# A change to a kernel

A Trainium2 kernel in raw Bass. Each change is traced through the code before it is run; then its result is given, and at the end why.

## The inputs

From the reference program:

~~~python
D_MODEL = 1024
BATCH = 1
SEQ = 256
DEPTH = 2
EPS = 1e-6
ROPE_THETA = 10000.0
D_FF = 2816
CONV_K = 4
BLOCK = 128
D_MIX = 2 * D_MODEL
SSD_WIDTH = D_MIX // 2
SSD_HEAD_DIM = 64
SSD_HEADS = SSD_WIDTH // SSD_HEAD_DIM
SSD_GROUPS = 2
SSD_STATE = 128
SSD_CONV_DIM = SSD_WIDTH + 2 * SSD_GROUPS * SSD_STATE
SSD_CHUNK = 128
ML_WIDTH = D_MIX - SSD_WIDTH
ML_HEADS = 4
ML_V_DIM = ML_WIDTH // ML_HEADS
ML_QK_DIM = ML_V_DIM // 2
ML_CHUNK = 128
HY_SPLITS = (SSD_WIDTH, SSD_CONV_DIM, SSD_HEADS, ML_HEADS * ML_QK_DIM, ML_HEADS * ML_QK_DIM,
             ML_WIDTH, ML_WIDTH, ML_HEADS, ML_HEADS)
HY_IN = sum(HY_SPLITS)
ATT_HEAD_DIM = 64
ATT_HEADS = D_MODEL // ATT_HEAD_DIM
IDX_HEADS = ATT_HEADS // 2
IDX_DIM = ATT_HEAD_DIM
TOPK_MAX = 256
SA_SPLITS = (ATT_HEADS * ATT_HEAD_DIM, ATT_HEAD_DIM, ATT_HEAD_DIM, IDX_HEADS * IDX_DIM, IDX_DIM, IDX_HEADS)
SA_IN = sum(SA_SPLITS)
N_EVEN = (DEPTH + 1) // 2
N_ODD = DEPTH // 2
GRID_W = 64
NA_HEADS = 8
NA_HEAD_DIM = 64
def setup_inputs(seed=0):
    out = dict(first_inputs(seed))
    for name, value in second_inputs(seed + 1).items():
        if name != "x":
            out[name + "_2"] = value
    return out
def setup_inputs(seed=0):
    import zlib
    import numpy as np
    out = dict(_drawn_inputs(seed))
    spreads = {}
    factors = {'hy_conv_b': 2.89,
     'hy_d_skip': 3.611,
     'hy_igate_bias': 64.0,
     'hy_mlstm_norm': 3.438,
     'sa_q_norm': 8.0,
     'sa_k_norm': 8.0,
     'na_q_norm_2': 8.0,
     'na_k_norm_2': 8.0,
     'na_rpb_2': 5.971,
     'gla_gf_up_2': 2.669,
     'gla_gf_bias_2': 22.546,
     'gla_gb_bias_2': 43.04,
     'gla_out_norm_2': 3.886,
     'mla_cq_norm_2': 8.0,
     'mla_ckv_norm_2': 8.0,
     'mla_q_norm_2': 8.0,
     'mla_k_norm_2': 8.0,
     'ffn2_norm_2': 2.696,
     'gla_gb_up_2': 8.0}
    for name, (base, spread) in spreads.items():
        noise = np.random.default_rng([zlib.crc32(name.encode()), seed]).standard_normal(out[name].shape)
        drawn = base * np.exp(spread * noise) if base else spread * noise
        out[name] = __import__('jax').numpy.asarray(drawn.astype(out[name].dtype))
    for name, factor in factors.items():
        out[name] = (out[name] * factor).astype(out[name].dtype)
    return out
~~~

## The kernel

This version passes the check below. Parts that the changes do not touch are left out, as marked.

~~~python
from contextlib import ExitStack
import concourse.bass as bass
import numpy as np
from concourse import mybir
F32 = mybir.dt.float32
F32R = mybir.dt.float32r
BF16 = mybir.dt.bfloat16
I32 = mybir.dt.int32
ALU = mybir.AluOpType
ACT = mybir.ActivationFunctionType
AX = mybir.AxisListType
P = 128
S = 256
TT = S // P
D = 1024
KD = D // P
FF = 2816
DEPTH = 2
EPS = 1e-6
NEG = -1e30
TAKEN_KEY = -3e38
# ... lines 22 to 25 left out
COLS = 256
# ... lines 27 to 34 left out
ML_H = 4
# ... lines 36 to 46 left out
SA_H, SA_IH, SA_D = 16, 8, 64
SA_IN = SA_H * SA_D + 2 * SA_D + SA_IH * SA_D + SA_D + SA_IH
SA_K, SA_V, SA_QI = 1024, 1088, 1152
SA_KI, SA_WI = SA_QI + SA_IH * SA_D, SA_QI + SA_IH * SA_D + SA_D
SA_TILES = (4, 5, 6, 0, 1, 2, 3)
SA_W = [min(COLS, SA_IN - i * COLS) for i in SA_TILES]
SA_ROW = P + S
# ... lines 54 to 59 left out
MLA_H, MLA_NOPE, MLA_R, MLA_DV = 4, 128, 64, 128
# ... lines 61 to 68 left out
G_CW, G_CB, G_SSD, G_ML, G_GLA, G_CQ, G_CKV = 96, 144, 156, 164, 172, 174, 178
# ... lines 70 to 75 left out
C_ID, C_CAUS_T, C_INV = 0, 128, 256
# ... lines 77 to 86 left out
def constants():
# ... lines 88 to 99 left out
    for at, m in ((C_LE, i <= j), (C_GT, i > j), (C_GE, i >= j), (C_LT, i < j)):
        c[:, at:at + P] = same & m
    half = MLA_R // 2
# ... lines 103 to 111 left out
        self.at = {}
    def __call__(self, sem, n=1):
        self.at[sem.name] = self.at.get(sem.name, 0) + n
# ... lines 115 to 117 left out
        self.next, self.uses, self.filled = 0, [0] * 4, [0] * 4
    def take(self, by_piece=False):
        b = self.next
        self.next = (b + 1) % 4
        self.uses[b] += 1
        self.filled[b] += not by_piece
        return b
class Thread:
    def __init__(self, e, step):
        self.e, self.step = e, step
        self.see, self.banks, self.piece = Tally(), Banks(), 0
    def link(self, ins):
        ins.then_inc(self.step, 1)
        self.e.wait_ge(self.step, self.see(self.step))
    def done(self, ins, sem):
        ins.then_inc(sem, 1)
        self.e.wait_ge(sem, self.see(sem))
def two_blocks(nc, A, out):
    with ExitStack() as ctx:
        def sb(name, shape, dt=F32, where=ctx):
            return where.enter_context(nc.sbuf_tensor(name, shape, dt))
        def sem(name):
            return ctx.enter_context(nc.semaphore(name))
        xT = sb("xT", [P, KD, S])
        hT = sb("hT", [P, 2, KD, S], F32R)
# ... lines 143 to 146 left out
        parts = (part_hi, part_lo)
# ... lines 148 to 154 left out
        gated_room = ctx.enter_context(nc.sbuf_tensor("gated_room", [P, 2048], F32))
# ... lines 156 to 165 left out
        squares = sb("squares", [P, 2048])
# ... lines 167 to 173 left out
        stat = sb("stat", [P, 4, 32])
# ... lines 175 to 177 left out
        acc = ctx.enter_context(nc.psum_tensor("acc", [P, 4, 512], F32))
        bank = ctx.enter_context(nc.psum_tensor("bank", [P, 4, 512], F32))
# ... lines 180 to 186 left out
        ctx.enter_context(nc.sbuf_tensor("later_room", [P, TT * SSD_W + ML_H * S], F32))
# ... lines 188 to 219 left out
        with ExitStack() as m:
# ... lines 221 to 224 left out
            with ExitStack() as g:
                sa = sb("sa", [P, TT, SA_IN], where=g)
                sa_kd = sb("sa_kd", [P, TT, 2, P], where=g)
                sa_qT = sb("sa_qT", [P, 8, S], where=g)
                sa_kT = sb("sa_kT", [P, 1, S], where=g)
                sa_qiT = sb("sa_qiT", [P, 4, S], where=g)
                sa_kiT = sb("sa_kiT", [P, 1, S], where=g)
                sa_sc = sb("sa_sc", [P, SA_ROW], where=g)
                sa_m8 = sb("sa_m8", [P, TT, 8], where=g)
                sa_bias = sb("sa_bias", [P, SA_ROW], F32R, where=g)
                sa_ident = sb("sa_ident", [P, P], F32R, where=g)
                sa_index = sb("sa_index", [P, SA_IH, SA_ROW], where=g)
# ... lines 237 to 243 stand in the diff
            z = sb("z", [P, TT, Z_IN], where=m)
            mix = sb("mix", [P, TT, D], where=m)
            gt = sb("gt", [P, TT, D], where=m)
# ... lines 247 to 274 left out
            a_in = squares[:, 1024:2048].rearrange("p (h a n) -> p h a n", h=GLA_H, a=TT)
# ... lines 276 to 282 left out
        x_in = [sem(f"x_in{i}") for i in range(2)]
        sa_score, sa_max, sa_exp, sa_norm = sem("sa_score_full"), sem("sa_max_ready"), sem("sa_exp_ready"), sem("sa_norm_ready")
        sa_flip, sa_flipped, sa_value = sem("sa_flip_full"), sem("sa_flipped"), sem("sa_value_full")
# ... lines 286 to 291 stand in the diff
            sem("na_flip_full"), sem("na_flipped"), sem("na_value_full"), sem("na_out_hi"), sem("na_out_lo"))
        na_src, mla_src, c_squares, c_roots = sem("na_src"), sem("mla_src"), sem("c_squares"), sem("c_roots")
        gl_in, gl_log, gl_decays = sem("gl_in"), sem("gl_log"), sem("gl_decays")
# ... lines 295 to 317 left out
        norm_src, squares_ready = sem("norm_src"), sem("squares_ready")
        flip_src = sem("flip_src")
# ... lines 320 to 324 left out
        ident = const[:, C_ID:C_ID + P]
# ... lines 326 to 344 left out
        def claim(t, by_piece=False):
# ... lines 346 to 370 left out
        def split_hi(t, n, i=None):
            if n < len(PIECES):
                size = PIECES[n]
                t.e.wait_ge(raw_in[n % SLOTS], later(16 * (n // SLOTS + 1), i, 16 * LOOP // SLOTS))
                t.e.activation(part_hi[:, n % SLOTS, 0:size], raw[:, n % SLOTS, 0:size], ACT.Copy).then_inc(hi_ready, 1)
        def split_lo(t, n, i=None):
            if n < len(PIECES):
                size = PIECES[n]
                t.e.wait_ge(hi_ready, later(n + 1, i, LOOP))
                t.e.tensor_tensor(part_lo[:, n % SLOTS, 0:size], raw[:, n % SLOTS, 0:size],
                                  part_hi[:, n % SLOTS, 0:size].bitcast(F32), ALU.subtract).then_inc(lo_ready, 1)
        def next_hi(t):
            t.piece += 1
            split_hi(t, t.piece - 1 + LEAD)
# ... lines 385 to 456 left out
        def down_tile(pe, rows_hl, moving, d, first, last):
            for g, w in PASSES:
                mm = pe.matmul(acc[:, d // 2, (d % 2) * S:(d % 2 + 1) * S], rows_hl(w)[:, d * P:(d + 1) * P], moving(g),
                               start=(first and d % 2 == 0 and g + w == 0), stop=(last and g == 1),
                               skip_group_check=True)
            return mm
        def ffn_down(pe, c, s, first=False, last=False):
# ... lines 464 to 667 left out
        def root_vector(t, total, d, last_factor=False):
            dve = t.e
            o, n = total.offset % 32, total.shape[-1]
            v, y, w = (stat[:, j, o:o + n] for j in (1, 2, 3))
            t.link(dve.tensor_scalar(v, total, 1.0 / d, EPS, ALU.mult, ALU.add))
            t.link(dve.tensor_scalar(y.bitcast(I32), v.bitcast(I32), -0.5, float(0x5f3759df), ALU.mult, ALU.add))
            def weight():
                if n == 1:
                    t.link(dve.scalar_tensor_tensor(w, y, y, v, ALU.mult, ALU.mult))
                else:
                    t.link(dve.tensor_tensor(w, y, y, ALU.mult))
                    t.link(dve.tensor_tensor(w, w, v, ALU.mult))
            weight()
            t.link(dve.scalar_tensor_tensor(total, w, 0.375, w, ALU.mult, ALU.mult))
            t.link(dve.scalar_tensor_tensor(total, w, -1.25, total, ALU.mult, ALU.add))
            t.link(dve.scalar_tensor_tensor(y, total, 1.875, y, ALU.add, ALU.mult))
            weight()
            t.link(dve.tensor_scalar(w, w, -0.5, 1.5, ALU.mult, ALU.add))
            if last_factor:
                return y, w
            t.link(dve.tensor_tensor(y, y, w, ALU.mult))
            return y
# ... lines 690 to 711 left out
        def flip_tensor(t, src, n, rows_out=P, order=None):
            pe, out = t.e, []
            pe.wait_ge(flip_src, t.see(flip_src))
            for k0 in range(0, n, 2):
                b = claim(t)
                out.append((taken[b], t.banks.uses[b]))
                for k in range(k0, min(k0 + 2, n)):
                    for a in range(TT):
                        o = (k - k0) * S + a * P
                        mm = pe.transpose(bank[0:rows_out, b, o:o + P], src(k, a), ident if order is None else order)
                mm.then_inc(full[b], 1)
            return out
# ... lines 724 to 742 left out
        def flip_scalar(t, dst, n, scale=None, rows_out=P):
# ... lines 744 to 754 left out
        def flip_vector(t, dst, n, scale=None, rows_out=P):
# ... lines 756 to 759 left out
        def split_flip_scalar(t, dst, n, scale=None):
# ... lines 761 to 768 left out
        def split_flip_vector(t, dst, n, scale=None, signal=True):
# ... lines 770 to 782 left out
        def project_tensor(t, widths, feature_major=False, h_waits=None, root=False):
            pe = t.e
            for i, w in enumerate(widths):
                s = arrived(t)
                b = claim(t, by_piece=True)
                for a in range(2):
                    def product(k, p, q, first, last):
                        if feature_major:
                            return pe.matmul(bank[:, b, a * S:(a + 1) * S], slot_cols(s, q)[:, k, a * P:(a + 1) * P],
                                             hT[:, p, k, :], start=first, stop=last)
                        return pe.matmul(bank[:, b, a * COLS:a * COLS + w], hT[:, p, k, a * P:(a + 1) * P],
                                         slot_cols(s, q, w)[:, k, :], start=first, stop=last)
                    if h_waits and a == 0:
                        for ks, low in ((range(0, 6), False), (range(0, 4), True), (range(6, KD), False), (range(4, KD), True)):
                            for k in ks:
                                h_waits[low](k)
                                if low:
                                    mm = product(k, 1, 0, False, k == KD - 1)
                                else:
                                    product(k, 0, 0, k == 0, False)
                                    product(k, 0, 1, False, False)
                    else:
                        for k in range(KD):
                            for p, q in PASSES:
                                mm = product(k, p, q, k == 0 and p + q == 0, k == KD - 1 and p == 1)
                    if root and i == 1 and a == 0:
                        root_col_tensor(t)
                mm.then_inc(piece_done, 1)
                if root and i == 1:
                    root_row_tensor(t)
                h_waits = None
# ... lines 814 to 830 left out
        def project_rows_vector(t, dsts, scale=1.0):
# ... lines 832 to 880 left out
        def out_piece(t, actT, k0, first=False, last=False):
# ... lines 882 to 892 left out
            def evicted(b):
                return taken[b], t.banks.uses[b]
# ... lines 895 to 1028 left out
            def values(c, heads):
                for h in heads:
                    b = claim(t)
                    mm = pe.matmul(bank[:, b, 0:ML_VA], ml_decay[:, h // 2, h % 2 * S + c * P:h % 2 * S + (c + 1) * P],
                                   mv[:, c, h, :], start=True, stop=(c == 0))
                    if c:
                        mm = pe.matmul(bank[:, b, 0:ML_VA], qw[:, h, :], cst[:, h, :], start=False, stop=True)
                    mm.then_inc(full[b], 1)
# ... lines 1037 to 1075 left out
        def hybrid_scalar(t):
# ... lines 1077 to 1168 left out
            def values(c, heads):
                for h in heads:
                    b = filled(t)
                    act.activation(hm[:, c, h, :], bank[:, b, 0:ML_VA], ACT.Copy)
                    if c:
                        act.wait_ge(*squared[h])
                    squared.append((taken[b], t.banks.uses[b]))
                    act.activation(junk[:, h, :], bank[:, b, 0:ML_V], ACT.Square,
                                   accum_out=stat[:, 0, 8 + c * ML_H + h:9 + c * ML_H + h]).then_inc(taken[b], 1)
            def squares_of(g):
                act.wait_ge(hy_gated, g + 1)
                for a in range(TT):
                    ins = act.activation(zg[:, a, g * 512:(g + 1) * 512], xs[:, a, g * 512:(g + 1) * 512], ACT.Square,
                                         accum_out=stat[:, 0, 2 * a + g:2 * a + g + 1])
                ins.then_inc(hy_squares, 1)
# ... lines 1184 to 1207 left out
        def hybrid_vector(t):
            dve = t.e
            r = lambda n, k=SSD_H: hrow[0:k, n, :]
            def evicted(b):
                return taken[b], t.banks.uses[b]
# ... lines 1213 to 1232 left out
            first = []
# ... lines 1234 to 1303 left out
            def take():
                b = t.banks.take()
                return evicted(b)
# ... lines 1307 to 1371 left out
            dve.tensor_tensor(kw[:, :, :], bank_of(b).rearrange("p (h n) -> p h n", h=ML_H),
                              cols[:, 0, 56:60].unsqueeze(2).to_broadcast([P, ML_H, P]), ALU.mult).then_inc(taken[b], 1)
# ... lines 1374 to 1398 left out
            dve.sem_inc(hy_roots, 1)
# ... lines 1400 to 1438 left out
        SA_PARTS = ((0, 0, P), (1, P, S))
        def index_tensor(t, h0):
            pe, made = t.e, []
            for h in range(h0, h0 + 4):
                b = claim(t)
                r = 64 * (h % 2)
                for a, o, n in SA_PARTS:
# ... lines 1446 to 1450 left out
        def out_rows_tensor(t, k0):
            pe = t.e
            s = arrived(t)
            for d in range(KD):
                for k in (k0, k0 + 1):
# ... lines 1456 to 1464 stand in the diff
        def out_rows_tail(t):
            pe = t.e
            s = arrived(t)
# ... lines 1468 to 1474 stand in the diff
            mm.then_inc(piece_done, 1)
        def sparse_tensor(t):
            pe = t.e
            all_taken(t)
            project_tensor(t, SA_W[0:4], h_waits=hT_waits(t), root=True)
            index_in = flip_tensor(t, lambda k, a: sa[:, a, SA_QI + k * P:SA_QI + (k + 1) * P], 4)
            index_in += flip_tensor(t, lambda k, a: sa_kd[:, a, 1, :], 1)
            project_tensor(t, SA_W[4:5])
# ... lines 1483 to 1487 left out
            pe.matmul(acc[:, 2, 0:SA_ROW], sa_ident[:, :], sa_bias[:, :], start=True, stop=False, skip_group_check=True)
            pe.wait_ge(sa_diag_made, 1)
            for h in range(SA_IH):
                pe.wait_ge(*made[h])
                for a, o, n in SA_PARTS:
# ... lines 1493 to 1560 stand in the diff
                r = 64 * (h % 2)
                return lambda part: dst[r:r + 64, part, h // 2, :], r, 64
            return at
        def head_views(ap, at, heads, d=64):
            v = ap[:, :, at:at + heads * d].rearrange("p a (h d) -> p a h d", d=d)
            return v
        def index_scalar(t, h0):
            for h in range(h0, h0 + 4):
                b = filled(t)
                t.e.activation(sa_index[:, h, :], bank[:, b, 0:SA_ROW], ACT.Relu,
                               scale=float(SA_IH) ** -0.5 * float(SA_D) ** -0.5).then_inc(taken[b], 1)
        def flip_scaled_scalar(t, dst, n, scale=1.0):
            for k0 in range(0, n, 2):
                m = min(2, n - k0)
                b = filled(t)
                t.e.activation(dst[:, k0:k0 + m, :], bank[:, b, 0:m * S].rearrange("p (k s) -> p k s", s=S), ACT.Copy,
                               scale=scale).then_inc(taken[b], 1)
        def head_root(h):
            return stat[:, 2, 16 * (h // 8):16 * (h // 8) + 16].rearrange("p (a n) -> p n a", a=TT)[:, h % 8, :]
        def sparse_scalar(t):
            act = t.e
            tiles = [sa[:, :, i * COLS:i * COLS + w] for i, w in zip(SA_TILES, SA_W)]
# ... lines 1583 to 1591 left out
            def squares_of(tile, at):
                return act.activation(squares[:, 0:1024].rearrange("p (a n d) -> p a n d", a=TT, d=64)[:, :, at:at + 4, :],
                                      tile.rearrange("p a (n d) -> p a n d", d=64), ACT.Square)
# ... lines 1595 to 1606 left out
            act.activation(squares[:, 1024:1024 + TT * 64].rearrange("p (a d) -> p a d", a=TT), sa[:, :, SA_K:SA_K + 64],
                           ACT.Square).then_inc(squares_ready, 1)
            diagonals(0)
            first = out_of(3)
            flip_scaled_scalar(t, sa_qiT, 4)
            flip_scaled_scalar(t, sa_kiT, 1)
            diagonals(1).then_inc(sa_diag_made, 1)
            act.wait_ge(*first)
            squares_of(tiles[3], 0)
            next_hi(t)
            second = out_of(4)
            act.wait_ge(*second)
            squares_of(tiles[4], 4).then_inc(squares_ready, 1)
# ... lines 1620 to 1663 stand in the diff
            n0 = t.piece
# ... lines 1665 to 1676 stand in the diff
            def joined(v, heads):
                tmp = temps(heads)
                dve.tensor_tensor(v[:, :, :, 0:32], tmp[0], tmp[1], ALU.subtract)
                t.link(dve.tensor_tensor(v[:, :, :, 32:64], tmp[2], tmp[3], ALU.add))
            plain = (cos, sin, sin, cos)
            gained = [sa_rope[:, n, :, :] for n in range(4)]
# ... lines 1683 to 1685 left out
            dve.tensor_scalar(sa_ident[:, :], ident, NEG, None, ALU.mult)
            for a, o, n in SA_PARTS:
# ... lines 1688 to 1700 left out
            dve.sem_inc(flip_src, 2)
            dve.wait_ge(squares_ready, t.see(squares_ready))
            t.link(dve.tensor_reduce(stat[:, 0, 16:18], squares[:, 1024:1024 + TT * 64].rearrange("p (a d) -> p a d", a=TT),
                                     AX.X, ALU.add))
            y = root_vector(t, stat[:, 0, 16:18], 64)
            v = head_views(sa, SA_K, 1)
            k_rows = sa[:, :, SA_K:SA_K + 64]
            t.link(dve.tensor_tensor(k_rows, k_rows, y.unsqueeze(2).to_broadcast([P, TT, 64]), ALU.mult))
            t.link(dve.tensor_tensor(v, v, rows[:, R_SAK:R_SAK + 64].unsqueeze(1).unsqueeze(1)
                                     .to_broadcast([P, TT, 1, 64]), ALU.mult))
            turn(v, 1, plain)
            joined(v, 1)
            for n in range(2):
# ... lines 1714 to 1720 stand in the diff
            next_lo(t)
            next_lo(t)
            for _ in range(3):
                t.banks.take()
            b = t.banks.take(by_piece=True)
            dve.wait_ge(taken[b], t.banks.uses[b])
            turn(first, 8, gained, some=slice(4, 8))
# ... lines 1728 to 1744 stand in the diff
                for a, o, n in SA_PARTS:
                    ins = dve.max(sa_m8[:, a, :], rest[:, o:o + n])
# ... lines 1747 to 1793 stand in the diff
                for i in tiles:
                    load_cols(t, A["w_in_2"][l], i * COLS, min(COLS, Z_IN - i * COLS))
            def load_gates(n):
# ... lines 1797 to 1815 left out
        def evicted(t, b):
            return taken[b], t.banks.uses[b]
# ... lines 1818 to 1869 left out
        def combine(t, n):
# ... lines 1871 to 1880 left out
            dve.sem_inc(acc_taken, 4)
            t.see(acc_taken, 4)
            dve.sem_inc(gt_free, 1)
        def combine_half(t, n):
# ... lines 1885 to 1897 left out
            dve.sem_inc(acc_taken, 2)
            t.see(acc_taken, 2)
        def na_tensor(t, l):
            pe = t.e
            base = NA_H * l
            lo = lambda h: 64 * (h % 2)
# ... lines 1904 to 1923 left out
            for i in range(NA_H + 3):
# ... lines 1925 to 1945 left out
                if h >= 0:
# ... lines 1947 to 1950 left out
                    for st in range(TT):
                        mm = pe.matmul(acc[r:r + 64, 3, 0:S], z[:, st, Z_NV + h * 64:Z_NV + (h + 1) * 64],
                                       soft_pT[:, h % 2, st * S:(st + 1) * S], start=(st == 0), stop=(st == TT - 1),
                                       skip_group_check=True)
# ... lines 1955 to 1959 left out
        def na_scalar(t, l):
# ... lines 1961 to 1982 left out
            def exponential(i):
                act.wait_ge(na_max, base + i + 1)
                for a in range(TT):
                    ins = act.activation(soft[:, i % 3, a, :], soft[:, i % 3, a, :], ACT.Exp,
                                         bias=soft_m[:, i % 2, 0, a:a + 1], accum_out=soft_m[:, i % 2, 1, a:a + 1])
# ... lines 1988 to 2448 left out
        def c_gain(l, k):
            at = (G_CQ if k < 2 else G_CKV) + 2 * l + k % 2
            return gain[:, at:at + 1]
        def triple_vector(t, l):
# ... lines 2453 to 2470 left out
            tables = [gt[:, n, 512:768].rearrange("p (n a c) -> p n a c", n=4, a=TT) for n in range(2)]
            cos = late(C_COS, 64).rearrange("p (a c) -> p a c", a=TT)
            sin = late(C_SIN, 64).rearrange("p (a c) -> p a c", a=TT)
            for at, table in zip((R_MQ, R_MK), tables):
                lo, hi = (rows[:, at + P + n:at + P + n + 32].unsqueeze(1).to_broadcast([P, TT, 32]) for n in (0, 32))
# ... lines 2476 to 2500 left out
            def turn(lo, hi, table, out_lo, out_hi, tmp):
                for n, v in enumerate((lo, hi, lo, hi)):
                    ins = dve.tensor_tensor(tmp[n], v, table(n), ALU.mult)
                t.link(ins)
                dve.tensor_tensor(out_lo, tmp[0], tmp[1], ALU.subtract)
                t.link(dve.tensor_tensor(out_hi, tmp[2], tmp[3], ALU.add))
# ... lines 2507 to 2604 left out
        def _(sp):
# ... lines 2606 to 2619 left out
        at = 0
# ... lines 2621 to 2625 left out
        at = 0
# ... lines 2627 to 2655 left out
        def _(act):
            t = Thread(act, steps["act"])
            act.dma_start(ident, A["constants"][:, 0:P]).then_inc(first_in, 16)
            act.dma_start(*first_gain).then_inc(first_in, 16)
            for half in range(2):
                c = slice(half * 512, (half + 1) * 512)
                act.dma_start(x_tok[:, :, c], A["x"][0].rearrange("(a p) d -> p a d", p=P)[:, :, c]).then_inc(x_in[half], 16)
            b = filled(t)
            act.activation(gain[:, 0:N_GF], bank[:, b, 0:N_GF], ACT.Copy).then_inc(taken[b], 1)
            act.wait_ge(taken[b], t.banks.uses[b])
            for b in range(4):
                act.wait_ge(x_ready, t.see(x_ready))
                for k in (2 * b, 2 * b + 1):
                    act.activation(hT[:, 0, k, :], xT[:, k, :], ACT.Copy, scale=gain[:, k:k + 1]).then_inc(hT_hi, 1)
# ... lines 2670 to 2672 left out
            act.activation(squares[:, :], xT[:, :, :].rearrange("p k s -> p (k s)"), ACT.Square).then_inc(x_squares, 1)
# ... lines 2674 to 2682 left out
            for c in range(4):
                b = filled(t)
                act.activation(x_tok[:, :, c * S:(c + 1) * S], halves(b), ACT.Copy).then_inc(x_token, 1)
        @block.gpsimd
        def _(pool):
# ... lines 2688 to 2699 left out
            def layer_rows(l):
                for at, n, v in ((R_GB, 256, A["gla_gf_bias_2"]), (R_GB + 256, 256, A["gla_gb_bias_2"]),
                                 (R_MQ, 192, A["mla_q_norm_2"]), (R_MK, 192, A["mla_k_norm_2"])):
                    pool.dma_start(rows[:, at:at + n], v[l].partition_broadcast(P)).then_inc(later_in, 16)
                for d, v in enumerate((A["gla_gf_up_2"], A["gla_gb_up_2"])):
                    pool.dma_start(gate_up[:, d, :], v[l]).then_inc(later_in, 16)
            layer_rows(0)
# ... lines 2707 to 2712 stand in the diff
                if l:
                    layer_rows(l)
                rpb = A["na_rpb_2"]
                for a in range(TT):
                    for half in range(2):
                        for r in range(ROWS):
                            row = r - (2 * a + half) + WIN_R - 1
# ... lines 2720 to 2723 left out
                            pool.wait_ge(piece_done, pieces_through(l + 1) + 5 + (2 * a + half) * ROWS + r)
# ... lines 2725 to 2730 left out
                pool.sem_inc(bias_ready, 1)
        @block.vector
        def _(dve):
# ... lines 2734 to 2747 left out
            for k in range(KD):
                if k % 2 == 0:
                    dve.wait_ge(hT_hi, t.see(hT_hi, 2))
                dve.scalar_tensor_tensor(hT[:, 1, k, :], xT[:, k, :], gain[:, k:k + 1], hT[:, 0, k, :].bitcast(F32),
                                         ALU.mult, ALU.subtract).then_inc(hT_ready, 1)
# ... lines 2753 to 2755 left out
            for n in range(4):
# ... lines 2757 to 2763 left out
                if n in (1, 2):
                    dve.sem_inc(bias_room, 1)
# ... lines 2766 to 2770 left out
        def _(pe):
            t = Thread(pe, steps["pe"])
            t.acc_uses = t.roots = 0
            pe.sem_inc(piece_done, SLOTS)
# ... lines 2775 to 2821 left out
~~~

## The check

Each version is built for the chip and then run in the instruction-level simulator with its race detector on. The run must end, and the outputs must be finite and agree with the reference within bounds. A version can fail by a data race, a semaphore race, a deadlock, NaN or inf, wrong values, a read of memory that it has not written, or a refusal by the build. The simulator fills memory that was never written with NaN and refuses most reads of bytes that still belong to an earlier tile.

## Change 1, to the kernel above

~~~diff
--- before.py
+++ after.py
@@ -237,7 +237,7 @@
                 sa_rope = sb("sa_rope", [P, 4, TT, 32], where=g)
                 sa_prob = sb("sa_prob", [P, 3, SA_ROW], where=g)
                 sa_pT = sb("sa_pT", [P, 2, SA_ROW], where=g)
-                sa_m = sb("sa_m", [P, 2, 2, TT], where=g)
+                sa_m = sb("sa_m", [P, 4, 2, TT], where=g)
                 sa_r = sb("sa_r", [P, 2, TT], where=g)
                 sa_rt = sb("sa_rt", [P, 4 * TT * (SA_IH + 1) * 32], where=g)
                 sa_diag = sb("sa_diag", [P, TT, SA_IH, P], where=g)
@@ -286,6 +286,8 @@
         sa_out_hi, sa_out_lo = sem("sa_out_hi"), sem("sa_out_lo")
         sa_mask, sa_diag_made, sa_summed = sem("sa_mask_ready"), sem("sa_diag_made"), sem("sa_index_summed")
         sa_late_full, sa_late_taken = sem("sa_late_query_full"), sem("sa_late_query_taken")
+        sa_late_squares, sa_late_turned = sem("sa_late_squares"), sem("sa_late_query_turned")
+        sa_mean, sa_root = sem("sa_mean_square_ready"), sem("sa_root_ready")
         na_score, na_biased, na_max, na_exp, na_norm = (
             sem("na_score_full"), sem("na_biased"), sem("na_max_ready"), sem("na_exp_ready"), sem("na_norm_ready"))
         na_flip, na_flipped, na_value, na_hi, na_lo = (
@@ -1456,9 +1458,9 @@
                     mm = down_tile(pe, lambda w: slot_rows(s, w)[:, k - k0, :], lambda g: hT[:, g, k, :], d, k == 0,
                                    k == KD - 1)
             mm.then_inc(piece_done, 1)
-        OUT_STEPS = (8, 12, 16)
-        HI_STEPS = (8, 8, 12, 16)
-        LOW_STEPS = (7, 8, 8, 12, 12)
+        OUT_STEPS = (4, 6, 8)
+        HI_STEPS = (4, 4, 6, 8)
+        LOW_STEPS = (3, 4, 4, 6, 6)
         def head_banks(t, to_come=0):
             b = (t.banks.next + to_come - 1) % 4
             return ((b + 1) % 4, (b + 2) % 4), (b + 3) % 4, b
@@ -1468,7 +1470,7 @@
             order = [(d, k) for k in (6, 7) for d in range(4)] + [(d, k) for d in range(4, KD) for k in (6, 7)]
             for d, k in order:
                 if k == 7 and d == 0:
-                    pe.wait_ge(sa_out_lo, SA_H)
+                    pe.wait_ge(sa_out_lo, SA_H // 2)
                 mm = down_tile(pe, lambda w: slot_rows(s, w)[:, k - 6, :], lambda g: hT[:, g, k, :], d, False, k == KD - 1)
                 if k == 7 and d in (1, 3, 5):
                     mm.then_inc(acc_full, 1)
@@ -1493,68 +1495,78 @@
                     mm = pe.matmul(acc[:, 2, o:o + n], sa_diag[:, a, h, :], sa_index[:, h, o:o + n],
                                    start=False, stop=(h == SA_IH - 1), skip_group_check=True)
             mm.then_inc(sa_summed, 1)
-            project_tensor(t, SA_W[5:6])
             heads_in_flips = flip_tensor(t, lambda k, a: sa_kd[:, a, 0, :], 1)
             heads_in_flips += flip_tensor(t, lambda k, a: sa[:, a, k * P:(k + 1) * P], 2)
-            project_tensor(t, SA_W[6:7])
+            project_tensor(t, SA_W[5:6])
             for evicted_at in heads_in_flips:
                 pe.wait_ge(*evicted_at)
-            pe.wait_ge(sa_mask, 1)
-            last_piece = evicted(t, (t.banks.next - 1) % 4)
             lo = lambda h: 64 * (h % 2)
-            score_banks, flip_bank, value_bank = head_banks(t, 1)
-            for i in range(SA_H + 3):
-                if i < SA_H:
-                    if i > 1:
-                        pe.wait_ge(sa_exp, i - 1)
-                    if i == SA_H // 2:
+            def scores(j):
+                for a, o, n in SA_PARTS:
+                    for i in (2 * j, 2 * j + 1):
+                        mm = pe.matmul(score_rows(i)[:, o:o + n], sa_qT[lo(i):lo(i) + 64, j, a * P:(a + 1) * P],
+                                       sa_kT[lo(i):lo(i) + 64, 0, 0:n], start=True, stop=True)
+                mm.then_inc(sa_score, 1)
+            def flips(h):
+                pe.wait_ge(sa_norm, h + 1)
+                if h:
+                    pe.wait_ge(sa_flipped, h)
+                for o in (0, P, 2 * P):
+                    mm = pe.transpose(bank[:, flip_bank, o:o + P], sa_prob[:, h % 3, o:o + P], ident)
+                mm.then_inc(sa_flip, 1)
+            def values(h):
+                pe.wait_ge(sa_flipped, h + 1)
+                if h > 1:
+                    pe.wait_ge(sa_out_lo, h // 2)
+                r = lo(h)
+                pe.matmul(bank[r:r + 64, value_bank, 0:S], sa[:, 0, SA_V:SA_V + SA_D], sa_pT[:, h % 2, 0:S],
+                          start=True, stop=False, skip_group_check=True)
+                pe.matmul(bank[r:r + 64, value_bank, P:S], sa[:, 1, SA_V:SA_V + SA_D], sa_pT[:, h % 2, S:SA_ROW],
+                          start=False, stop=True, skip_group_check=True).then_inc(sa_value, 1)
+            score_banks, flip_bank, value_bank = head_banks(t, 2)
+            score_rows = lambda i: acc[:, 2 + i, :] if i < 2 else bank[:, score_banks[i % 2], :]
+            pe.wait_ge(sa_max, 0 + 1)
+            scores(0)
+            project_tensor(t, SA_W[6:7])
+            last_piece = evicted(t, flip_bank)
+            pe.wait_ge(*evicted(t, score_banks[1]))
+            for j in range(1, SA_H // 2 + 2):
+                if j < SA_H // 2:
+                    if j > 1:
+                        pe.wait_ge(sa_max, 1 + 2 * j)
+                    if j == 2:
+                        pe.wait_ge(*second_flips[0])
+                    if j == SA_H // 4:
                         pe.wait_ge(sa_late_taken, 1)
-                    if i == 4:
-                        pe.wait_ge(*second_flips[0])
-                    b = score_banks[i % 2]
-                    pe.matmul(bank[:, b, 0:SA_ROW], sa_ident[:, :], sa_bias[:, :], start=True, stop=False,
-                              skip_group_check=True)
-                    for a, o, n in SA_PARTS:
-                        mm = pe.matmul(bank[:, b, o:o + n], sa_qT[lo(i):lo(i) + 64, i // 2, a * P:(a + 1) * P],
-                                       sa_kT[lo(i):lo(i) + 64, 0, 0:n], start=False, stop=True, skip_group_check=True)
-                    mm.then_inc(sa_score, 1)
-                if i == 1:
-                    second_flips = flip_tensor(t, lambda k, a: sa[:, a, (k + 2) * P:(k + 3) * P], 2)
-                if i == 2:
-                    pe.wait_ge(*last_piece)
-                if i == SA_H // 2 - 1:
-                    pe.wait_ge(flip_src, t.see(flip_src))
+                    scores(j)
+                if j == SA_H // 4 - 1:
+                    pe.wait_ge(sa_late_turned, 1)
                     for k in range(4):
                         for a in range(TT):
                             o = (k % 2) * S + a * P
                             mm = pe.transpose(acc[:, k // 2, o:o + P], sa[:, a, (k + 4) * P:(k + 5) * P], ident)
                     mm.then_inc(sa_late_full, 1)
-                if i in OUT_STEPS:
-                    if i == OUT_STEPS[0]:
+                if j in OUT_STEPS[0:2]:
+                    if j == OUT_STEPS[0]:
                         acc_is_free(t)
-                    pe.wait_ge(sa_out_lo, i - 4)
-                    out_rows_tensor(t, 2 * OUT_STEPS.index(i))
-                h = i - 2
-                if 0 <= h < SA_H:
-                    pe.wait_ge(sa_norm, h + 1)
-                    if h:
-                        pe.wait_ge(sa_flipped, h)
-                    for n, o in enumerate((0, P, 2 * P)):
-                        mm = pe.transpose(bank[:, flip_bank, o:o + P], sa_prob[:, h % 3, o:o + P], ident)
-                    mm.then_inc(sa_flip, 1)
-                h = i - 3
-                if h >= 0:
-                    pe.wait_ge(sa_flipped, h + 1)
-                    if h == 0:
-                        pe.wait_ge(*second_flips[0])
-                    if h > 1:
-                        pe.wait_ge(sa_out_lo, h - 1)
-                    r = lo(h)
-                    pe.matmul(bank[r:r + 64, value_bank, 0:S], sa[:, 0, SA_V:SA_V + SA_D], sa_pT[:, h % 2, 0:S],
-                              start=True, stop=False, skip_group_check=True)
-                    pe.matmul(bank[r:r + 64, value_bank, P:S], sa[:, 1, SA_V:SA_V + SA_D], sa_pT[:, h % 2, S:SA_ROW],
-                              start=False, stop=True, skip_group_check=True).then_inc(sa_value, 1)
-            pe.wait_ge(sa_out_lo, SA_H - 2)
+                    pe.wait_ge(sa_out_lo, j - 2)
+                    out_rows_tensor(t, 2 * OUT_STEPS.index(j))
+                if j > 1:
+                    values(2 * j - 4)
+                if j == 1:
+                    pe.wait_ge(*last_piece)
+                if j <= SA_H // 2:
+                    flips(2 * j - 2)
+                if j == 1:
+                    second_flips = flip_tensor(t, lambda k, a: sa[:, a, (k + 2) * P:(k + 3) * P], 2)
+                if j > 1:
+                    values(2 * j - 3)
+                if j <= SA_H // 2:
+                    flips(2 * j - 1)
+                if j == OUT_STEPS[2]:
+                    pe.wait_ge(sa_out_lo, j - 2)
+                    out_rows_tensor(t, 2 * OUT_STEPS.index(j))
+            pe.wait_ge(sa_out_lo, SA_H // 2 - 1)
             out_rows_tail(t)
         def pair_of(dst):
             def at(h):
@@ -1620,44 +1632,58 @@
             index_scalar(t, 0)
             index_scalar(t, 4)
             next_hi(t)
-            act.activation(gated_room[:, 0:1], ident[:, 0:1], ACT.Exp)
+            act.activation(gated_room[:, 0:1], ident[:, 0:1], ACT.Ln, bias=1.0)
+            def root_of(half):
+                v, w = stat[:, 1, 16 * half:16 * half + 16], stat[:, 3, 16 * half:16 * half + 16]
+                act.wait_ge(sa_mean, half + 1)
+                t.link(act.activation(w, v, ACT.Ln))
+                t.link(act.activation(v, w, ACT.Exp, scale=-0.5))
+                act.activation(stat[:, 2, 16 * half:16 * half + 16], v, ACT.Copy, scale=-1.0).then_inc(sa_root, 1)
+            flip_scaled_scalar(t, sa_kT, 1)
+            flip_scaled_scalar(t, sa_qT[:, 0:2, :], 2, float(SA_D) ** -0.5)
+            root_of(0)
             third = out_of(5)
             act.wait_ge(*third)
             act.wait_ge(norm_src, t.see(norm_src))
-            squares_of(tiles[5], 0)
-            flip_scaled_scalar(t, sa_kT, 1)
-            flip_scaled_scalar(t, sa_qT[:, 0:2, :], 2, float(SA_D) ** -0.5)
+            squares_of(tiles[5], 0).then_inc(sa_late_squares, 1)
+            score_banks, flip_bank, value_bank = head_banks(t, 2)
+            def exp_of(i):
+                act.wait_ge(sa_max, 2 + i)
+                for a, o, n in SA_PARTS:
+                    ins = act.activation(sa_prob[:, i % 3, o:o + n], sa_index[:, i % 4, o:o + n], ACT.Exp, scale=-1.0,
+                                         bias=sa_m[:, i % 4, 0, a:a + 1], accum_out=sa_m[:, i % 4, 1, a:a + 1])
+                ins.then_inc(sa_exp, 1)
+            def flipped(h):
+                act.wait_ge(sa_flip, h + 1)
+                act.activation(sa_pT[:, h % 2, :], bank[:, flip_bank, 0:SA_ROW], ACT.Copy).then_inc(sa_flipped, 1)
             next_hi(t)
+            exp_of(0)
             last = out_of(6)
+            exp_of(1)
             act.wait_ge(*last)
-            squares_of(tiles[6], 4).then_inc(squares_ready, 1)
-            t.see(squares_ready, 3)
-            score_banks, flip_bank, value_bank = head_banks(t, 1)
-            for i in range(SA_H + 3):
-                if i < SA_H:
-                    act.wait_ge(sa_max, i + 1)
-                    for a, o, n in SA_PARTS:
-                        ins = act.activation(sa_prob[:, i % 3, o:o + n], bank[:, score_banks[i % 2], o:o + n], ACT.Exp,
-                                             bias=sa_m[:, i % 2, 0, a:a + 1], scale=head_root(i)[:, a:a + 1],
-                                             accum_out=sa_m[:, i % 2, 1, a:a + 1])
-                    ins.then_inc(sa_exp, 1)
-                if i == 1:
+            squares_of(tiles[6], 4).then_inc(sa_late_squares, 1)
+            for j in range(1, SA_H // 2 + 2):
+                if j <= SA_H // 2:
+                    flipped(2 * j - 2)
+                if j == 1:
                     flip_scaled_scalar(t, sa_qT[:, 2:4, :], 2, float(SA_D) ** -0.5)
-                if i == SA_H // 2 - 1:
+                if j == 2:
+                    root_of(1)
+                if j < SA_H // 2:
+                    exp_of(2 * j)
+                if j == SA_H // 4 - 1:
                     act.wait_ge(sa_late_full, 1)
                     act.activation(sa_qT[:, 4:8, :].rearrange("p (b k) s -> p b (k s)", b=2), acc[:, 0:2, :], ACT.Copy,
                                    scale=float(SA_D) ** -0.5).then_inc(sa_late_taken, 1)
-                for _ in range(HI_STEPS.count(i)):
+                if j > 1:
+                    act.wait_ge(sa_value, 2 * j - 2)
+                    act.activation(hT[:, 0, j - 2, :], bank[:, value_bank, 0:S], ACT.Copy).then_inc(sa_out_hi, 1)
+                if j <= SA_H // 2:
+                    flipped(2 * j - 1)
+                if j < SA_H // 2:
+                    exp_of(2 * j + 1)
+                for _ in range(HI_STEPS.count(j)):
                     next_hi(t)
-                h = i - 2
-                if 0 <= h < SA_H:
-                    act.wait_ge(sa_flip, h + 1)
-                    act.activation(sa_pT[:, h % 2, :], bank[:, flip_bank, 0:SA_ROW], ACT.Copy).then_inc(sa_flipped, 1)
-                h = i - 3
-                if h >= 0:
-                    act.wait_ge(sa_value, h + 1)
-                    r = 64 * (h % 2)
-                    act.activation(hT[r:r + 64, 0, h // 2, :], bank[r:r + 64, value_bank, 0:S], ACT.Copy).then_inc(sa_out_hi, 1)
         def sparse_vector(t):
             dve = t.e
             cos, sin = rope1[:, 0, :, :], rope1[:, 1, :, :]
@@ -1665,12 +1691,12 @@
             def temps(heads):
                 return [sa_rt[:, n * TT * heads * 32:(n + 1) * TT * heads * 32]
                         .rearrange("p (a h c) -> p a h c", a=TT, h=heads) for n in range(4)]
-            def turn(v, heads, tables, parts=(0, 1, 2, 3), some=None):
+            def turn(v, heads, tables, some=None):
                 some = some or slice(0, heads)
                 n_some = some.stop - some.start
                 tmp = [x[:, :, some, :] for x in temps(heads)]
                 lo, hi = v[:, :, some, 0:32], v[:, :, some, 32:64]
-                for n in parts:
+                for n in range(4):
                     ins = dve.tensor_tensor(tmp[n], (lo, hi)[n % 2], tables[n].unsqueeze(2).to_broadcast([P, TT, n_some, 32]),
                                             ALU.mult)
                 t.link(ins)
@@ -1714,7 +1740,7 @@
                 ins = dve.tensor_copy(sa_kd[:, :, 0, n * 64:(n + 1) * 64], k_rows)
             t.link(ins)
             dve.sem_inc(flip_src, 1)
-            first, second = head_views(sa, 0, 8), head_views(sa, 512, 8)
+            first = head_views(sa, 0, 8)
             b = t.banks.take(by_piece=True)
             dve.wait_ge(taken[b], t.banks.uses[b])
             turn(first, 8, gained, some=slice(0, 4))
@@ -1728,17 +1754,21 @@
             dve.wait_ge(squares_ready, t.see(squares_ready))
             joined(first, 8)
             dve.sem_inc(flip_src, 2)
+            def mean_of(half):
+                dve.tensor_scalar(stat[:, 1, 16 * half:16 * half + 16], stat[:, 0, 16 * half:16 * half + 16], 1.0 / SA_D, EPS,
+                                  ALU.mult, ALU.add).then_inc(sa_mean, 1)
             t.link(dve.tensor_reduce(stat[:, 0, 0:16], squares[:, 0:1024].rearrange("p (n d) -> p n d", n=16), AX.X, ALU.add))
             dve.sem_inc(norm_src, 1)
-            root_vector(t, stat[:, 0, 0:16], 64)
+            mean_of(0)
             for _ in range(4 + 4):
                 t.banks.take()
-            t.banks.take(by_piece=True)
             for _ in range(2):
                 t.banks.take()
             t.banks.take(by_piece=True)
+            score_banks, flip_bank, value_bank = head_banks(t, 2)
+            score_rows = lambda i: acc[:, 2 + i, :] if i < 2 else bank[:, score_banks[i % 2], :]
+            t.banks.take(by_piece=True)
             t.banks.take()
-            score_banks, flip_bank, value_bank = head_banks(t)
             dve.wait_ge(sa_summed, 1)
             for turn_n in range(TOPK // 8):
                 rest = acc[:, 2, :] if turn_n == 0 else sa_sc
@@ -1747,47 +1777,57 @@
                 t.link(ins)
                 for a, o, n in SA_PARTS:
                     ins = dve.match_replace(sa_sc[:, o:o + n], sa_m8[:, a, :], rest[:, o:o + n], TAKEN_KEY)
+                if turn_n:
+                    t.link(ins)
+                else:
+                    t.done(ins, sa_max)
+            for a, o, n in SA_PARTS:
+                ins = dve.scalar_tensor_tensor(sa_sc[:, o:o + n], sa_sc[:, o:o + n], 0.5 * TAKEN_KEY,
+                                               sa_bias[:, o:o + n].bitcast(F32), ALU.is_gt, ALU.max)
+            t.link(ins)
+            t.link(dve.tensor_scalar(sa_sc[:, :], sa_sc[:, :], NEG, None, ALU.mult))
+            dve.wait_ge(sa_root, 1)
+            def masked(i):
+                dve.wait_ge(sa_score, i // 2 + 1)
+                for a, o, n in SA_PARTS:
+                    ins = dve.tensor_tensor_reduce(sa_index[:, i % 4, o:o + n], score_rows(i)[:, o:o + n], sa_sc[:, o:o + n],
+                                                   head_root(i)[:, a:a + 1], -NEG, ALU.add, ALU.min, sa_m[:, i % 4, 0, a:a + 1])
+                ins.then_inc(sa_max, 1)
+            def normed(h):
+                dve.wait_ge(sa_exp, h + 1)
+                t.link(dve.reciprocal(sa_r[:, h % 2, :], sa_m[:, h % 4, 1, :]))
+                for a, o, n in SA_PARTS:
+                    ins = dve.tensor_scalar(sa_prob[:, h % 3, o:o + n], sa_prob[:, h % 3, o:o + n],
+                                            sa_r[:, h % 2, a:a + 1], None, ALU.mult)
+                ins.then_inc(sa_norm, 1)
+            def late_sums(at):
+                dve.wait_ge(sa_late_squares, at // 4 + 1)
+                ins = dve.tensor_reduce(stat[:, 0, 16:32].rearrange("p (a n) -> p a n", a=TT)[:, :, at:at + 4],
+                                        squares[:, 0:1024].rearrange("p (a n d) -> p a n d", a=TT, d=64)[:, :, at:at + 4, :],
+                                        AX.X, ALU.add)
                 t.link(ins)
-            for a, o, n in SA_PARTS:
-                ins = dve.scalar_tensor_tensor(sa_bias[:, o:o + n], sa_sc[:, o:o + n], 0.5 * TAKEN_KEY,
-                                               sa_bias[:, o:o + n].bitcast(F32), ALU.is_gt, ALU.max)
-            ins.then_inc(sa_mask, 1)
-            for i in range(SA_H + 3):
-                if i < SA_H:
-                    dve.wait_ge(sa_score, i + 1)
-                    for a, o, n in SA_PARTS:
-                        ins = dve.tensor_reduce(sa_m[:, i % 2, 0, a:a + 1], bank[:, score_banks[i % 2], o:o + n], AX.X,
-                                                ALU.max, negate=True)
-                    t.link(ins)
-                    dve.tensor_tensor(sa_m[:, i % 2, 0, :], sa_m[:, i % 2, 0, :], head_root(i), ALU.mult).then_inc(sa_max, 1)
-                h = i - 1
-                if 0 <= h < SA_H:
-                    dve.wait_ge(sa_exp, h + 1)
-                    t.link(dve.reciprocal(sa_r[:, h % 2, :], sa_m[:, h % 2, 1, :]))
-                    for a, o, n in SA_PARTS:
-                        ins = dve.tensor_scalar(sa_prob[:, h % 3, o:o + n], sa_prob[:, h % 3, o:o + n],
-                                                sa_r[:, h % 2, a:a + 1], None, ALU.mult)
-                    ins.then_inc(sa_norm, 1)
-                if i == 2:
-                    dve.wait_ge(squares_ready, t.see(squares_ready))
-                    t.link(dve.tensor_reduce(stat[:, 0, 16:32], squares[:, 0:1024].rearrange("p (n d) -> p n d", n=16), AX.X,
-                                             ALU.add))
-                if i == 3:
-                    root_vector(t, stat[:, 0, 16:32], 64)
-                if i in (4, 5):
-                    turn(second, 8, gained, ((0, 1), (2, 3))[i - 4])
-                if i == 6:
-                    joined(second, 8)
-                    dve.sem_inc(flip_src, 1)
+            for j in range(SA_H // 2 + 2):
+                if j == SA_H // 4:
+                    dve.wait_ge(sa_root, 2)
+                if j < SA_H // 2:
+                    masked(2 * j)
+                if 1 <= j <= SA_H // 2:
+                    normed(2 * j - 1)
+                if j < SA_H // 2:
+                    masked(2 * j + 1)
+                if j < 2:
+                    late_sums(4 * j)
+                if j == 1:
+                    mean_of(1)
+                if j > 1:
+                    dve.wait_ge(sa_out_hi, j - 1)
+                    dve.tensor_tensor(hT[:, 1, j - 2, :], bank[:, value_bank, 0:S], hT[:, 0, j - 2, :].bitcast(F32),
+                                      ALU.subtract).then_inc(sa_out_lo, 1)
+                if j < SA_H // 2:
+                    normed(2 * j)
                 for n, step in enumerate(LOW_STEPS):
-                    if step == i:
+                    if step == j:
                         split_lo(t, n0 + 7 + n)
-                h = i - 3
-                if h >= 0:
-                    dve.wait_ge(sa_out_hi, h + 1)
-                    r = 64 * (h % 2)
-                    dve.tensor_tensor(hT[r:r + 64, 1, h // 2, :], bank[r:r + 64, value_bank, 0:S],
-                                      hT[r:r + 64, 0, h // 2, :].bitcast(F32), ALU.subtract).then_inc(sa_out_lo, 1)
             t.piece = n0 + 9
         def triple_sync(t, l):
             def load_z(tiles):
@@ -2707,6 +2747,16 @@
             pool.wait_ge(later_in, later_loaded(0))
             def pieces_through(n):
                 return SLOTS + sum(len(FFN_PIECES) + len(m) for m in MIXER_PIECES[:n + 1]) + n * len(FFN_PIECES)
+            second = head_views(sa, 512, 8)
+            halves_of = (second[:, :, :, 0:32], second[:, :, :, 32:64])
+            turned = [sa_rt[:, n * 512:(n + 1) * 512].rearrange("p (a h c) -> p a h c", a=TT, h=8) for n in range(4)]
+            pool.wait_ge(sa_late_squares, 2)
+            for n in range(4):
+                ins = pool.tensor_tensor(turned[n], halves_of[n % 2],
+                                         sa_rope[:, n, :, :].unsqueeze(2).to_broadcast([P, TT, 8, 32]), ALU.mult)
+            t.link(ins)
+            pool.tensor_tensor(halves_of[0], turned[0], turned[1], ALU.subtract)
+            t.done(pool.tensor_tensor(halves_of[1], turned[2], turned[3], ALU.add), sa_late_turned)
             win = late(C_WIN, GRID_W)
             for l in range(DEPTH):
                 pool.wait_ge(bias_room, l + 1)
~~~

### Trace

1. Hunks in order.
 - `sa_m` goes from 2 to 4 slots (+32 bytes per partition).
 - New semaphores: `sa_late_squares`, `sa_late_turned`, `sa_mean`, `sa_root`.
 - `OUT_STEPS`, `HI_STEPS` and `LOW_STEPS` are roughly halved; `out_rows_tail` waits for 8, not 16.
 - PE: piece 5 moves behind the head flips, piece 6 behind `scores(0)`. Scores run by pair, heads 0 and 1 into `acc[:, 2:4]`.
 - ACT: `root_of` by Ln and Exp; exponentials read `sa_index`; a pair of heads is evicted at once; `t.see(squares_ready, 3)` goes.
 - DVE: `turn` loses `parts`; `mean_of`; the mask ends in `sa_sc`; `tensor_tensor_reduce` in `masked`; sums in halves.
 - Pool: the late query rotation in `sa_rt` and `sa`.

2. Do the bank numbers agree? Let x be the next bank after the indexer. On PE, kd takes x, the first query flip x+1, piece 5 x+2. `head_banks(t, 2)` has next = x+3, so b = x: scores x+1 and x+2, flip x+3, value x. ACT calls it after two flips and `out_of(5)`, so x+3. DVE takes 4+4, two, one piece, then calls: x+3. They agree. Piece 6 takes x+3, the flip bank; `last_piece = evicted(t, flip_bank)` is waited before `flips(0)`. `second_flips` takes x, the value bank; `pe.wait_ge(*second_flips[0])` at j = 2 precedes `values(0)`. Bank x+1 is covered by `heads_in_flips`, x+2 by `evicted(t, score_banks[1])`.

3. `acc[:, 2]`: does `scores(0)` overwrite index scores still being read? Turn 0's `max` and `match_replace` read it, and `t.done(ins, sa_max)` follows; PE waits `sa_max >= 1`. Later turns read `sa_sc`. `acc[:, 3]` is written before `acc_is_free`; its earlier readers stand in omitted lines, though the h waits of the first projection cover the feature tiles made from it. At j = 4, `out_rows_tensor` reuses banks 2 and 3 after `sa_max >= 9`, so heads 0 and 1 are consumed.

4. Score ring. For j > 1 the wait is `sa_max >= 1 + 2j`: the turn-0 increment plus heads 0 to 2j-1. At j = 2 that is 5, heads 0 to 3; banks x+1 and x+2 held heads 2 and 3. At j = 7 it is 15. Within a pair, even heads use rows 0:64 and one bank, odd heads rows 64:128 and another, so two row tiles never share a bank. The second `start=True` clears bits, not data, as the Trainium skill's PSUM page states; neither part accumulates.

5. Is the masking sign right? `sa_sc` becomes 1 where masked, then times NEG: -1e30. `root_of` leaves -rstd in `stat[:, 2]`. Read as (score + mask) times scale, `masked` gives -score·r, with about +1e30·r where masked, and its minimum is minus the row maximum. `ACT.Exp` with scale -1 and that bias gives exp(score·r - max). Scale, sign, min and the start value 1e30 fit that reading. The Trainium skill does not say how this instruction places its scale. The inputs are one PSUM tensor, one SBUF tensor and a [P, 1] pointer.

6. Rings of `sa_index` and `sa_m`: can `masked(2j)` overwrite slot 2j%4 before `exp_of(2j-4)` reads it? DVE ran `normed(2j-2)` first, which waited `sa_exp >= 2j-1`. For `masked(2j+1)`, `normed(2j-1)` stands ahead. The first writes of `sa_index` follow `sa_summed`, after PE's last read of it. Ring closed.

7. `sa_prob` has three slots. `exp_of(2j)` follows `flipped(2j-3)` from the trip before; `exp_of(2j+1)` follows `flipped(2j-2)`. Both waited `sa_flip`, so PE had read the slot. `sa_pT`: `flips(2j-2)` stands behind `values(2j-4)` on PE, and matmuls complete in program order by the TensorE page. The increment therefore covers the read.

8. Value bank: `values(h)` waits `sa_out_lo >= h // 2`. ACT at j waits `sa_value >= 2j-2`, both heads of pair j-2; DVE waits `sa_out_hi >= j-1`. At j = 9 these are 16 and 8. The tail waits 7, then 8 for k = 7. Out pieces at j = 4, 6, 8 wait 2, 4, 6 and read k up to 1, 3, 5.

9. Deadlock trial. PE `scores(0)` needs only turn 0. DVE `masked(0)` needs `sa_root >= 1`; ACT gives it after `mean_of(0)`, which precedes the top-k turns. `late_sums(0)` needs piece 5's squares, given by ACT before `exp_of(0)`. `late_sums(4)` needs piece 6, which PE runs without waiting on DVE beyond turn 0. `mean_of(1)` at j = 1 feeds `root_of(1)` at j = 2, and DVE waits root 2 at j = 4. PE at j = 3 needs `sa_late_turned`; Pool needs `sa_late_squares >= 2`. No cycle shows. Weight splits at j = 3, 4, 4, 6, 6 against 4, 4, 6, 8 keep the former order; LEAD and SLOTS are omitted.

10. Pool's `sa_rt` use: DVE's last read is in `joined(first, 8)`, linked before `norm_src`; ACT waits `norm_src` before the late squares that release Pool. The products are linked before the subtraction, and `t.done` covers both writes by the time PE transposes. Pool works within partitions and never touches PSUM. Its `Thread` name `t` and most of the waits ahead of this code are in omitted lines.

11. `root_of`: `mean_of` increments on the instruction writing `stat[:, 1]`; Ln and Exp are linked; the copy increments `sa_root`. The k root used columns 16:18 earlier on DVE and is finished. `late_sums` writes [a, n] halves matching `head_root`.

12. Counts of removed waits. `flip_src` loses one increment and one PE wait. On DVE, `squares_ready` loses one wait. ACT loses one increment but also `t.see(squares_ready, 3)` entirely, so its tally stays behind by two. Does a later ACT wait use it? No printed ACT line after it does, and the remaining scalar parts are omitted. This stays the open point; if used, it would let a wait pass early.

13. The printed lines close the rings, banks and counters. The riskiest new access is `scores(0)` into `acc[:, 2]`, closed by `t.done(ins, sa_max)` and `pe.wait_ge(sa_max, 0 + 1)`. The dropped ACT tally is the main residual risk and would show as a data race. The forecast is a pass.

Verdict before the run: it passes the check (chance of passing: 67 in 100).

### Result

The version passed the check.

## Why change 1 passed

A near version failed with a data race:

~~~text
PsumBankConflict: PSUM bank conflict (core 0): PE WRITE(bank) and the earlier Activation READ(bank) both use PSUM bank 7, partitions 0-31, and nothing orders them: the earlier instruction is Activation instruction #417 and engine PE is only synchronized with Activation instructions through #411.
Prior Instruction I-2000 : ACT Activation out=[dt.float32@sa_set+2248:[[3472, 128], [1, 256]]] in=[dt.float32@bank_set+1792:[[2048, 128], [1, 256]], 0, dt.float32@root_col_set+1:[[2, 128], [1, 1]], 0] func=ActivationFunctionType.Copy  update:S[bank_taken3]++1
[cut]
~~~

From that version to this one:

~~~diff
--- before.py
+++ after.py
@@ -1530,4 +1530,5 @@
             project_tensor(t, SA_W[6:7])
             last_piece = evicted(t, flip_bank)
+            pe.wait_ge(*evicted(t, score_banks[1]))
             for j in range(1, SA_H // 2 + 2):
                 if j < SA_H // 2:
@@ -1642,7 +1643,7 @@
             flip_scaled_scalar(t, sa_qT[:, 0:2, :], 2, float(SA_D) ** -0.5)
             root_of(0)
-            next_hi(t)
             third = out_of(5)
             act.wait_ge(*third)
+            act.wait_ge(norm_src, t.see(norm_src))
             squares_of(tiles[5], 0).then_inc(sa_late_squares, 1)
             score_banks, flip_bank, value_bank = head_banks(t, 2)
~~~

The easiest place to break is `scores(1)`, the first write of score bank x+2. Piece 5 was evicted from that bank by ACT's `third = out_of(5)`, and at j = 1 the `sa_max` wait is skipped, since it stands under `if j > 1`. The line that orders the write is `pe.wait_ge(*evicted(t, score_banks[1]))`, before the loop.

The near version lacks that line. Its message fits: bank 7 is index 3 of `bank`. The read at `bank_set+1792` is 3·512 + 256, the second half of that bank. The output `sa_set+2248` is 1736 + 512, so the second token tile at column 512, which is tile 2, the sixth in `SA_TILES`: piece 5. Its update is `bank_taken3`. PE was synchronized only through ACT #411 and the read is #417. The PE instruction is cut from the message; head 3 of `scores(1)` is the likely writer, the next PE write to that bank.

`heads_in_flips` covers x and x+1 only, and piece 6 lands in x+3. The rule comes from the message and from the Trainium skill's PSUM page: a TensorE write and a ScalarE read of one bank and quadrant at once collide.

On a chip. No chip run of this version is shown, and a pass in the simulator leaves that open.

The trace in hindsight. Step 2 decided it: it places piece 5 in x+2, the scores in x+1 and x+2, and names `evicted(t, score_banks[1])` as the cover for x+2; the near run shows that this cover is needed. Step 13 ranks `scores(0)` into `acc[:, 2]` as riskier, which no run tests. The pass settles for this run the scale placement of step 5 and the unseen ACT tally of step 12. The remarks on slots in step 9, on Pool's `Thread` in step 10, on earlier readers of `acc[:, 3]` in step 3 and on later uses in step 12 rested on left-out lines.

To carry over. When projection pieces are moved and later scores reuse their PSUM banks, recount the rotating bank of each piece and check that the first write into it waits for that piece's eviction, above all on the first trip, where the loop's ring wait is skipped.
